# A change to a kernel

A Trainium2 kernel in Tile. Each change is traced through the code before it is run; then its result is given, and at the end why.

## The inputs

From the reference program:

~~~python
D_MODEL = 1024
BATCH = 1
SEQ = 1024
DEPTH = 1
CHUNK = 64
N_META = 16
EPS = 1e-6
NEG = -1e30
ML_HEADS = 4
ML_DQK = 128
ML_DV = 256
ML_CONV = 4
GATE_CAP = 15.0
RT_HEADS = 4
RT_DQK = 128
RT_DV = 256
ROPE_BASE = 10000.0
D_MIX = ML_HEADS * ML_DV + RT_HEADS * RT_DV
COLUMN_SIZES = (
    ML_HEADS * ML_DQK,
    ML_HEADS * ML_DQK,
    ML_HEADS * ML_DV,
    ML_HEADS * ML_DV,
    ML_HEADS,
    ML_HEADS,
    RT_HEADS * RT_DQK,
    RT_HEADS * RT_DQK,
    RT_HEADS * RT_DV,
    RT_HEADS * RT_DV,
)
D_IN = sum(COLUMN_SIZES)
D_FF = 2816
FFN_CONV = 3
kernel_name = "hymba_mlstm_retention_convffn"
_drawn_inputs = setup_inputs
def setup_inputs(seed: int = 0) -> dict:
    key = jax.random.key(seed)
    ks = jax.random.split(key, 20)
    f32 = jnp.float32
    nrm = lambda k, s, sc: jax.random.normal(k, s, f32) * sc
    return {
        "x": nrm(ks[0], (BATCH, SEQ, D_MODEL), 1.0),
        "meta_tokens": nrm(ks[1], (N_META, D_MODEL), 1.0),
        "norm_mix_g": 1.0 + nrm(ks[2], (DEPTH, D_MODEL), 0.02),
        "w_in": nrm(ks[3], (DEPTH, D_MODEL, D_IN), D_MODEL ** -0.5),
        "ml_conv_w": nrm(ks[4], (DEPTH, ML_CONV, 2 * ML_HEADS * ML_DQK), ML_CONV ** -0.5),
        "ml_b_i": nrm(ks[5], (DEPTH, ML_HEADS), 0.1),
        "ml_b_f": jnp.linspace(3.0, 6.0, ML_HEADS, dtype=f32)[None, :] + nrm(ks[6], (DEPTH, ML_HEADS), 0.1),
        "ml_norm_g": 1.0 + nrm(ks[7], (DEPTH, ML_HEADS * ML_DV), 0.02),
        "rt_norm_g": 1.0 + nrm(ks[8], (DEPTH, RT_HEADS * RT_DV), 0.02),
        "w_out": nrm(ks[9], (DEPTH, D_MIX, D_MODEL), D_MIX ** -0.5),
        "norm_ffn_g": 1.0 + nrm(ks[10], (DEPTH, D_MODEL), 0.02),
        "w_up": nrm(ks[11], (DEPTH, D_MODEL, D_FF), D_MODEL ** -0.5),
        "w_gate": nrm(ks[12], (DEPTH, D_MODEL, D_FF), D_MODEL ** -0.5),
        "ffn_conv_w": nrm(ks[13], (DEPTH, FFN_CONV, D_FF), FFN_CONV ** -0.5),
        "w_down": nrm(ks[14], (DEPTH, D_FF, D_MODEL), D_FF ** -0.5),
        "norm_final_g": 1.0 + nrm(ks[15], (D_MODEL,), 0.02),
    }
def setup_inputs(seed=0):
    import zlib
    import numpy as np
    out = dict(_drawn_inputs(seed))
    spreads = {}
    factors = {'ml_b_i': 64.0,
     'ml_norm_g': 81.505,
     'rt_norm_g': 77.357,
     'norm_ffn_g': 12.533,
     'norm_final_g': 23.495}
    for name, (base, spread) in spreads.items():
        noise = np.random.default_rng([zlib.crc32(name.encode()), seed]).standard_normal(out[name].shape)
        drawn = base * np.exp(spread * noise) if base else spread * noise
        out[name] = __import__('jax').numpy.asarray(drawn.astype(out[name].dtype))
    for name, factor in factors.items():
        out[name] = (out[name] * factor).astype(out[name].dtype)
    return out
~~~

## The kernel

This version passes the check below. Parts that the changes do not touch are left out, as marked.

~~~python
import math
from contextlib import ExitStack
import numpy as np
import concourse.bass as bass
import concourse.tile as tile
from concourse import mybir
from concourse._compat import with_exitstack
F32 = mybir.dt.float32
F32R = mybir.dt.float32r
AF = mybir.ActivationFunctionType
ALU = mybir.AluOpType
PS = bass.MemoryType.PSUM
DR = bass.MemoryType.DRAM
P = 128
D = 1024
KB = D // P
META = 16
SEQ = 1024
T = META + SEQ
KEEP = 14
H = 4
DV = 256
FF = 2816
NFB = FF // P
NPAIR = NFB // 2
HB = 4 * P
XW = SEQ // 2 + 2
EPS = 1e-6
NEG = -1e30
KSCALE = 128.0 ** -0.5
UN = 4 * 264
CH = [(0, META)] + [(META + i * P, P) for i in range(SEQ // P)]
NCH = len(CH)
R36 = NCH * H
PIECES = [(0, 400, (0, 1, 2, 3)), (400, 784, (4, 5, 6)), (784, 1040, (7, 8))]
WMAX = 400
def piece_of(c):
    for i, (_, _, cs) in enumerate(PIECES):
        if c in cs:
            return i
def log_gamma():
    return np.log1p(-np.exp2(-(5.0 + np.arange(H, dtype=np.float64))))
V_MIX, V_FFN, V_FIN, V_MLG, V_RTG, V_CONV, V_FCONV, V_BI, V_BF = 0, 8, 16, 24, 32, 40, 72, 138, 139
V_N = 140
C_ID, C_M01, C_GV, C_GV0, C_EPS = 0, 128, 256, 260, 264
C_N = 268
@with_exitstack
def body(ctx, tc, h_in, vecs, cst, mask_in, rot, w_v0, w_v, w_fm, w_out, w_up, w_gate, w_down, out):
    nc = tc.nc
    lg = log_gamma()
    per = ctx.enter_context(tc.tile_pool(name="per", bufs=1))
    wraw = ctx.enter_context(tc.tile_pool(name="wraw", bufs=2))
    wsp = ctx.enter_context(tc.tile_pool(name="wsp", bufs=3))
    tmp = ctx.enter_context(tc.tile_pool(name="tmp", bufs=2))
    spare = {}
    def spare_tile(kind, name):
        if isinstance(spare[kind], list):
            spare[kind].append(spare[kind].pop(0))
            return spare[kind][-1]
        pool, tag, bufs, n = spare[kind]
        return pool.tile([P, n], F32, tag=tag, name=name, bufs=bufs)
    ps = ctx.enter_context(tc.tile_pool(name="ps", bufs=1, space=PS))
    dram = ctx.enter_context(tc.tile_pool(name="dram", bufs=1, space=DR))
    vec = per.tile([P, V_N], F32, name="vec")
    cs = per.tile([P, C_N], F32, name="cs")
    resid = per.tile([P, KB, T], F32, name="resid")
    uhf = per.tile([P, KB * T], F32R, name="uhf")
    ulf = per.tile([P, KB * T], F32R, name="ulf")
    uh, ul = (x.rearrange("p (k t) -> p k t", k=KB) for x in (uhf, ulf))
    mixed = ExitStack()
    mxp = mixed.enter_context(tc.tile_pool(name="mxp", bufs=1, side="right"))
    mh = mxp.tile([P, 2, T - KEEP], F32R, name="mh")
    ml = mxp.tile([P, 2, T - KEEP], F32R, name="ml")
    epsc = per.tile([P, 1], F32, name="epsc")
    Rb = per.tile([P, T], F32, name="Rb")
    ident = cs[:, C_ID:C_ID + P]
    NP = [(0, 144), (144, 400), (400, 784), (784, 1040)]
    nc.sync.dma_start(resid[:, :, 0:144], h_in[:, :, 0:144])
    nc.sync.dma_start(vec, vecs)
    nc.vector.memset(epsc, EPS)
    nc.scalar.activation(Rb[:, 0:1], epsc, AF.Square)
    PSB = {"pp": 3, "sA": 2, "num": 1, "upd": 1, "tr": 1}
    def pp(name, tag="pp"):
        return ps.tile([P, 512], F32, tag=tag, name=name, bufs=PSB[tag])
    units = []
    ready = {}
    issued = [0]
    def unit(key, src, n, eng="pool"):
        units.append((key, src, n, eng))
    def raw_tile(nm):
        return wraw.tile([P, UN], F32, tag="raw", name="raw_" + nm)
    def split_tiles(nm):
        return [wsp.tile([P, UN], F32R, tag=t, name=f"{t}_{nm}") for t in ("hi", "lo")]
    def issue(upto):
        while issued[0] < min(upto, len(units)):
            u = units[issued[0]]
            issued[0] += 1
            if callable(u[1]):
# ... lines 99 to 105 left out
            for c0, c1 in zip(cuts, cuts[1:]):
                nc.sync.dma_start(raw[:, c0:c1], src[:, c0:c1])
            hi, lo = split_tiles(nm)
            for i, (c0, c1) in enumerate(zip(cuts, cuts[1:])):
                e = nc.vector if eng == "dve" and i % 2 == 0 else nc.gpsimd
                nc.scalar.copy(hi[:, c0:c1], raw[:, c0:c1])
                e.tensor_tensor(lo[:, c0:c1], raw[:, c0:c1], hi[:, c0:c1].bitcast(F32), ALU.subtract)
            ready[key] = (hi, lo, raw)
    order = {}
    def need(key, ahead):
        if not order:
            order.update({u[0]: i for i, u in enumerate(units)})
        issue(order[key] + 1 + ahead)
        return ready[key]
    def u_v(h):
        for half in range(2):
            if h == 0:
                unit(("v", 0, half), w_v0[half], 4 * 264, eng="dve")
            else:
                unit(("v", h, half), w_v[h - 1, half], 4 * 256, eng="dve" if half else "pool")
    def u_f(h, kind, eng="pool"):
        j = {"q": 0, "k": 1, "o": 2}[kind]
        for b in range(2 if kind == "o" else 1):
            unit((kind, h, b), w_fm[h, j + b], D, eng=eng)
    def u_wo(h):
        for j in range(2):
            unit(("w", h, j), w_out[h, j], D)
# ... lines 133 to 143 left out
    u_wo(7)
    fpool = []
    fraws = {}
    fseq = [(kind, i) for i in range(NPAIR) for kind in ("up", "ga", "dn")]
    fsrc = {"up": w_up, "ga": w_gate, "dn": w_down}
    def fetch(u):
        if u >= len(fseq) or u in fraws:
            return
        kind, i = fseq[u]
        r = []
        for j in range(2):
            nm = f"{kind}{i}_{j}"
            t = raw_tile(nm) if u % 2 == 0 else fpool[0].tile([P, 2 * HB], F32, tag="fraw", name="fraw_" + nm, bufs=2)
            nc.sync.dma_start(t[:, :2 * HB], fsrc[kind][i, j])
            r.append((t[:, :HB], t[:, HB:2 * HB], t[:, :2 * HB]))
        fraws[u] = r
    def fsplit(nm, srcs):
        hi, lo = split_tiles(nm)
        o = 0
        for x in srcs:
            n = x.shape[1]
            nc.scalar.copy(hi[:, o:o + n], x)
            nc.gpsimd.tensor_tensor(lo[:, o:o + n], x, hi[:, o:o + n].bitcast(F32), ALU.subtract)
            o += n
        return hi, lo
    def fstep(u, s):
        kind, i = fseq[u]
        nm = f"{kind}{i}_{s}"
        fetch(u)
        (a11, a12, r0), (a21, a22, r1) = fraws[u]
        if s:
            fetch(u + 1)
        if kind == "dn":
            return fsplit(nm, [(r0, r1)[s]])
        if s == 0:
            return fsplit(nm, [r0])
        if s == 1:
            s1 = fpool[0].tile([P, HB], F32, tag="s1", name="s1_" + nm, bufs=1)
            fraws[u, "s1"] = s1
            nc.vector.tensor_tensor(s1, a21, a22, ALU.add)
            nc.vector.tensor_tensor(a21, a21, a11, ALU.subtract)
            nc.vector.tensor_tensor(a11, a11, s1, ALU.subtract)
            return fsplit(nm, [a11, a21])
        if s == 2:
            return fsplit(nm, [a22, fraws[u, "s1"]])
        nc.vector.tensor_tensor(a12, a12, a11, ALU.add)
        return fsplit(nm, [a12])
    for u, (kind, i) in enumerate(fseq):
        for s in range(2 if kind == "dn" else 4):
            units.append(((kind, i, s), lambda u=u, s=s: fstep(u, s)))
    def gained(kb, t0, t1, gcol, dve=False):
        g = vec[:, gcol + kb:gcol + kb + 1]
        if dve:
            nc.vector.tensor_scalar(uh[:, kb, t0:t1], resid[:, kb, t0:t1], g, None, ALU.mult)
        else:
            nc.scalar.activation(uh[:, kb, t0:t1], resid[:, kb, t0:t1], AF.Copy, scale=g)
        nc.vector.scalar_tensor_tensor(ul[:, kb, t0:t1], resid[:, kb, t0:t1], g, uh[:, kb, t0:t1].bitcast(F32), ALU.mult, ALU.subtract)
    def squares(ss, kb, t0, t1, nm, eng=None):
        n = t1 - t0
        dst = ss if kb == 0 else spare_tile("sq", f"sq{nm}_{kb}")
        nc.scalar.activation(dst[:, :n], resid[:, kb, t0:t1], AF.Square)
        if kb:
            (eng or nc.vector).tensor_tensor(ss[:, :n], ss[:, :n], dst[:, :n], ALU.add)
    def squares2(ss, t0, t1, nm):
        n = t1 - t0
        sq = [None] * KB
        for kb in (0, 4, 1, 5, 2, 6, 3, 7):
            sq[kb] = ss if kb == 0 else spare_tile("sq", f"sq{nm}_{kb}")
            nc.scalar.activation(sq[kb][:, :n], resid[:, kb, t0:t1], AF.Square)
            if kb % 4:
                e, b = (nc.vector, ss) if kb < 4 else (nc.gpsimd, sq[4])
                e.tensor_tensor(b[:, :n], b[:, :n], sq[kb][:, :n], ALU.add)
        nc.vector.tensor_tensor(ss[:, :n], ss[:, :n], sq[4][:, :n], ALU.add)
    def sumsq(nm):
        return spare_tile("ss", "ss" + nm)
    def rms(ss, t0, t1, nm, col, rb, ptags=("tr", "num")):
# ... lines 220 to 222 left out
        if t0 < META:
            subs.append((0, META - t0))
            o = META - t0
        while o < n:
            subs.append((o, min(P, n - o)))
            o += P
        ns = len(subs)
        pc = ps.tile([P, 512], F32, tag=ptags[0], name="pc" + nm)
        for i, (o, w) in enumerate(subs):
            nc.tensor.matmul(pc[:w, i:i + 1], ss[:, o:o + w], cs[:, C_M01 + P - 1:C_M01 + P], start=True, stop=True)
        i0 = 1 if subs[0][1] < P else 0
        if i0:
            w = subs[0][1]
            nc.scalar.activation(col[:w, 0:1], pc[:w, 0:1], AF.Sqrt, bias=epsc[:w], scale=1.0 / D)
            nc.vector.reciprocal(col[:w, 0:1], col[:w, 0:1])
        nc.scalar.activation(col[:, i0:ns], pc[:, i0:ns], AF.Sqrt, bias=epsc, scale=1.0 / D)
        nc.vector.reciprocal(col[:, i0:ns], col[:, i0:ns])
        pr = ps.tile([P, 512], F32, tag=ptags[1], name="pr" + nm)
        for i, (o, w) in enumerate(subs):
            nc.tensor.matmul(pr[:, o:o + w], col[:w, i:i + 1].to_broadcast([w, P]), ident[:w, :w], start=True, stop=True)
        nc.scalar.copy(rb, pr[:, :n])
    mix = ExitStack()
    st = mix.enter_context(tc.tile_pool(name="st", bufs=1))
    wk = mix.enter_context(tc.tile_pool(name="wk", bufs=2))
    cols = st.tile([P, 3, R36], F32, name="cols")
    dec = st.tile([P, R36], F32, name="dec")
    sig = st.tile([P, 2, T - KEEP], F32, name="sig")
    gts = st.tile([P, 2, NCH, H], F32, name="gts")
    nc.gpsimd.memset(gts[:, :, 0, :], 0.0)
    scr = dram.tile([2, R36, P], F32, name="scr")
    Rc = st.tile([P, NCH], F32, name="Rc")
    Rg = st.tile([P, H, NCH], F32, name="Rg")
    ug = st.tile([P, KB, 32], F32, name="ug")
    mask = st.tile([P, P], F32, name="mask")
    A1 = st.tile([P, T], F32, name="A1")
    A2 = st.tile([P, T], F32, name="A2")
    qT = st.tile([P, T], F32, name="qT")
    kT = st.tile([P, T], F32, name="kT")
    vh = st.tile([P, NCH, DV + 2], F32R, name="vh")
    vl = st.tile([P, NCH, DV + 2], F32R, name="vl")
    nc.gpsimd.memset(vh[:, 0, :].bitcast(F32), 0.0)
    nc.gpsimd.memset(vl[:, 0, :].bitcast(F32), 0.0)
    nc.gpsimd.memset(vh[:, :, DV:].bitcast(F32), 0.0)
    nc.gpsimd.memset(vl[:, :, DV:].bitcast(F32), 0.0)
    nc.gpsimd.memset(vh[:, :, DV:DV + 1].bitcast(F32), 1.0)
    def v_evac(h, c, L, src):
        r = Rc[:L, c:c + 1] if h < H else Rg[:L, h - H, c:c + 1]
        nc.scalar.activation(vh[:L, c, :DV], src[:L, :DV], AF.Copy, scale=r)
        nc.vector.scalar_tensor_tensor(vl[:L, c, :DV], src[:L, :DV], r, vh[:L, c, :DV].bitcast(F32), ALU.mult, ALU.subtract)
        if h == 0:
            nc.vector.tensor_scalar(gts[:L, :, c, :], src[:L, DV:DV + 8].rearrange("p (a b) -> p a b", a=2), Rc[:L, c:c + 1], None, ALU.mult)
    def v_group(h, c, tag="pp"):
        t0, L = CH[c]
        nv = 264 if h == 0 else 256
        U = [need(("v", h, i), 2 - i) for i in range(2)]
        pv = pp(f"pv{h}_{c}", tag)
        if c == 0:
# ... lines 280 to 283 left out
            t = wk.tile([P, WMAX], F32, tag="cv", name=f"v0_{h}", bufs=2)[:META]
            nc.scalar.copy(t[:, :nv], pv[:META, :nv])
            for j in range(1, 4):
                nc.vector.tensor_tensor(t[:, :nv], pv[32 * j:32 * j + META, :nv], t[:, :nv], ALU.add)
            return lambda: v_evac(h, 0, META, t)
        for kb in range(KB):
            hi, lo, _ = U[kb // 4]
            o = (kb % 4) * nv
            a, b = uh[:, kb, t0:t0 + L], ul[:, kb, t0:t0 + L]
            nc.tensor.matmul(pv[:L, :nv], a, hi[:, o:o + nv], start=kb == 0, stop=False)
            nc.tensor.matmul(pv[:L, :nv], a, lo[:, o:o + nv], start=False, stop=False)
            nc.tensor.matmul(pv[:L, :nv], b, hi[:, o:o + nv], start=False, stop=kb == KB - 1)
        return lambda: v_evac(h, c, L, pv)
    def fm_mms(pt, U, t0, t1):
        hi, lo, _ = U
        n = t1 - t0
        for kb in range(KB):
            a, b = hi[:, kb * P:(kb + 1) * P], lo[:, kb * P:(kb + 1) * P]
            nc.tensor.matmul(pt[:, :n], a, uh[:, kb, t0:t1], start=kb == 0, stop=False)
            nc.tensor.matmul(pt[:, :n], a, ul[:, kb, t0:t1], start=False, stop=False)
            nc.tensor.matmul(pt[:, :n], b, uh[:, kb, t0:t1], start=False, stop=kb == KB - 1)
    halo = {}
    def qk_group(h, kind, p):
        t0, t1, _ = PIECES[p]
        n = t1 - t0
        U = need((kind, h, 0), 2)
        pt = pp(f"p{kind}{h}_{p}")
        fm_mms(pt, U, t0, t1)
        dst = (qT if kind == "q" else kT)[:, t0:t1]
        raw = wk.tile([P, WMAX + 4], F32, tag="rawp", name=f"r{kind}{h}_{p}", bufs=2)
        if h < H:
            if p == 0:
                nc.gpsimd.memset(raw[:, :3], 0.0)
            else:
                pr, pn = halo[kind]
                nc.gpsimd.tensor_copy(raw[:, :3], pr[:, pn:pn + 3])
            halo[kind] = (raw, n)
            nc.vector.tensor_tensor(raw[:, 3:3 + n], pt[:, :n], Rb[:, t0:t1], ALU.mult)
            w = V_CONV + ((0 if kind == "q" else H) + h) * 4
            cv = wk.tile([P, WMAX], F32, tag="cv", name=f"cv{kind}{h}_{p}", bufs=2)
            nc.vector.tensor_scalar(cv[:, :n], raw[:, 3:3 + n], vec[:, w + 3:w + 4], None, ALU.mult)
            for j in (2, 1, 0):
                nc.vector.scalar_tensor_tensor(cv[:, :n], raw[:, j:j + n], vec[:, w + j:w + j + 1], cv[:, :n], ALU.mult, ALU.add)
            nc.scalar.activation(dst, cv[:, :n], AF.Silu)
        else:
            nc.vector.tensor_tensor(raw[:, :n], pt[:, :n], Rb[:, t0:t1], ALU.mult)
            sw = wk.tile([P, WMAX], F32, tag="cv", name=f"sw{kind}{h}_{p}", bufs=2)
            nc.vector.tensor_tensor(dst, raw[:, :n], A1[:, t0:t1], ALU.mult)
# ... lines 332 to 334 left out
    def o_group(h, b, p):
        t0, t1, _ = PIECES[p]
        t0 = max(t0, KEEP)
        n = t1 - t0
        U = need(("o", h, b), 2)
        pt = pp(f"po{h}_{b}_{p}")
        fm_mms(pt, U, t0, t1)
        s = sig[:, b, t0 - KEEP:t1 - KEEP]
        nc.vector.tensor_tensor(s, pt[:, :n], Rb[:, t0:t1], ALU.mult)
        nc.scalar.activation(s, s, AF.Sigmoid if h < H else AF.Silu)
    wtags = ("pp", "sA", "pp", "num", "pp", "sA", "upd")
    def wo_group(h, mb, p):
        t0, t1, _ = PIECES[p]
        t0 = max(t0, KEEP)
        n = t1 - t0
        s = slice(t0 - KEEP, t1 - KEEP)
        hi, lo, _ = need(("w", h, mb // 4), 1)
        pt = pp(f"pw{h}_{mb}_{p}", wtags[(p * 8 + mb) % 7] if h == 7 and p else "pp")
# ... lines 353 to 359 left out
    def gates():
        nrow = [0]
        nsm = [0]
        def row(nm):
            i = nrow[0]
            nrow[0] += 1
            return (A1, A2)[i // 8][:R36, (i % 8) * P:(i % 8 + 1) * P]
        def small(p, n):
            i = nsm[0]
            nsm[0] += n
            return A2[:p, 6 * P + i:6 * P + i + n]
        pg = ps.tile([P, 512], F32, tag="sA", name="pg", bufs=2)
# ... lines 372 to 399 left out
        pe = ps.tile([P, 512], F32, tag="sA", name="pe", bufs=2)
        nc.tensor.transpose(pe[0:1, 0:R36], b[:, P - 1:P], ident[:R36, :R36])
        nc.tensor.transpose(pe[0:1, 64:64 + R36], ce, ident[:R36, :R36])
        be = small(1, R36)
# ... lines 404 to 417 left out
        pf = ps.tile([P, 512], F32, tag="sA", name="pf", bufs=2)
# ... lines 419 to 432 left out
        nc.scalar.activation(b, b, AF.Exp, scale=2.0)
        nc.vector.tensor_scalar(t, t, math.log(KSCALE), None, ALU.add)
        pt = ps.tile([P, 512], F32, tag="sA", name="pt", bufs=2)
# ... lines 436 to 460 left out
    def split(src, n, nm, tag, eng):
        nb = 1 if tag == "S" else 2
        hi = wk.tile([P, n], F32R, tag=tag + "h", name=f"{nm}h", bufs=nb)
        lo = wk.tile([P, n], F32R, tag=tag + "l", name=f"{nm}l", bufs=nb)
        nc.scalar.copy(hi, src)
        eng.tensor_tensor(lo, src, hi.bitcast(F32), ALU.subtract)
        return hi, lo
    def scan_a(h, c):
        t0, L = CH[c]
        q, k = qT[:, t0:t0 + L], kT[:, t0:t0 + P]
        s = ps.tile([P, 512], F32, tag="sA", name=f"s{h}_{c}", bufs=2)
        nc.tensor.matmul(s[:, :L], k, q, start=True, stop=True)
        ptf = wk.tile([P, P], F32, tag="pt", name=f"pt{h}_{c}", bufs=2)
        last = c == NCH - 1
        kw = qd = None
        if not last:
            nc.tensor.transpose(s[:, P:2 * P], k, ident)
            kh = wk.tile([P, P], F32R, tag="kwh", name=f"kwh{h}_{c}", bufs=2)
            kl = wk.tile([P, P], F32R, tag="kwl", name=f"kwl{h}_{c}", bufs=2)
            kw = (kh, kl)
        if h < H:
# ... lines 482 to 486 left out
            if c:
                qf = wk.tile([P, P], F32, tag="qd", name=f"qd{h}_{c}", bufs=1)
# ... lines 489 to 497 left out
        pt = split(ptf[:, :L], L, f"pt{h}_{c}", "pt", nc.gpsimd)
        pre[c] = (pt, kw, qd)
    def mm3(out, a, b, start, stop):
        nc.tensor.matmul(out, a[0], b[0], start=start, stop=False)
        nc.tensor.matmul(out, a[0], b[1], start=False, stop=False)
        nc.tensor.matmul(out, a[1], b[0], start=False, stop=stop)
    def scan_b(h, c):
        L = CH[c][1]
        p = piece_of(c)
        slot = PIECES[p][2].index(c)
        nv = DV + 2 if h < H else DV
        pt, kw, qd = pre.pop(c)
        v = (vh[:, c, :nv], vl[:, c, :nv])
        if slot == 0:
            num = wk.tile([P, 4, DV + 2], F32, tag="num", name=f"num{h}_{p}", bufs=1)
            mv = wk.tile([P, 4, 2], F32, tag="mv", name=f"mv{h}_{p}", bufs=2)
# ... lines 514 to 518 left out
        num, mv = outs[p]
        if c < NCH - 1:
            up = ps.tile([P, 512], F32, tag="upd", name=f"u{h}_{c}")
            mm3(up[:, :nv], kw, v, True, True)
        pn = ps.tile([P, 512], F32, tag="num", name=f"n{h}_{c}")
# ... lines 524 to 528 left out
        if c < NCH - 1:
            C = wk.tile([P, DV + 2], F32, tag="C", name=f"C{h}_{c}", bufs=2)
# ... lines 531 to 535 left out
                nc.vector.scalar_tensor_tensor(C[:, :nv], state["C"][:, :nv], d, up[:, :nv], ALU.mult, ALU.add)
            state["C"] = C
            state["S"] = split(C[:, :nv], nv, f"S{h}_{c}", "S", nc.vector)
        sb = wk.tile([P, 6], F32, tag="bn", name=f"bn{h}_{c}", bufs=2)
        nc.vector.bn_stats(sb[:L], num[:L, slot, :DV])
        nc.vector.bn_aggr(mv[:L, slot, :], sb[:L])
    def post_steps(h, p):
        t0, t1, chs = PIECES[p]
        n = len(chs)
        m = {}
        def stats():
            num, mv = outs.pop(p)
            z = wk.tile([P, 4], F32, tag="z", name=f"z{h}_{p}", bufs=2)
# ... lines 549 to 558 left out
            for i, c in enumerate(chs):
                L = CH[c][1]
                nc.vector.tensor_scalar(num[:L, i, :DV], num[:L, i, :DV], mv[:L, i, 0:1], z[:L, i:i + 1], ALU.subtract, ALU.mult)
            m["num"] = num
        def half(b):
            num = m["num"]
            tr = ps.tile([P, 512], F32, tag="tr", name=f"tr{h}_{p}_{b}")
# ... lines 566 to 571 left out
            mx = wk.tile([P, WMAX], F32, tag="mx", name=f"mx{h}_{p}_{b}", bufs=2)
# ... lines 573 to 575 left out
            nc.vector.tensor_tensor(ml[:, b, s], mx[:, :w], mh[:, b, s].bitcast(F32), ALU.subtract)
        return [stats, lambda: half(0), lambda: half(1)]
    def ab(h, c):
        def f():
            if c + 1 < NCH:
                scan_a(h, c + 1)
            scan_b(h, c)
        return f
    def merge(main, side, start=0, stop=None):
        stop = len(main) if stop is None else stop
        done = 0
        for i, m in enumerate(main):
            m()
            if i + 1 > start:
                want = len(side) * min(i + 1 - start, stop - start) // (stop - start)
                while done < want:
                    side[done]()
                    done += 1
        while done < len(side):
            side[done]()
            done += 1
    spare["sq"] = [t[:, o:o + WMAX] for t in (qT, kT, sig[:, 0], sig[:, 1]) for o in (0, WMAX)]
    spare["ss"] = (wk, "mx", 2, WMAX)
    issue(2)
    nc.sync.dma_start(cs, cst)
    nc.sync.dma_start(mask, mask_in)
    for t0, t1 in NP[1:]:
        nc.sync.dma_start(resid[:, :, t0:t1], h_in[:, :, t0:t1])
    tags = {1: "pp", 0: "pp", 2: "pp", 3: "sA", 4: "sA", 5: "num", 6: "upd", 7: "pp", 8: "pp"}
    chunks = [(1, 0), (2, 3), (4, 5, 6), (7, 8)]
    evacs = []
    def first_norm(i):
        t0, t1 = NP[i]
        ss = sumsq(f"a{t0}")
        squares2(ss, t0, t1, f"a{t0}")
        rms(ss, t0, t1, f"a{t0}", Rc[:, min(chunks[i]):max(chunks[i]) + 1], Rb[:, t0:t1], ptags=("tr", "tr"))
        for f in evacs[i]:
            f()
    for i, (t0, t1) in enumerate(NP):
        for kb in range(KB):
            gained(kb, t0, t1, V_MIX, dve=i == 0 or kb % 4 == 0)
        if i == 0:
            nc.vector.tensor_tensor(ug, resid[:, :, :32], vec[:, V_MIX:V_MIX + KB].rearrange("p (k o) -> p k o", o=1).to_broadcast([P, KB, 32]), ALU.mult)
        evacs.append([v_group(0, c, tags[c]) for c in chunks[i]])
        if i:
            first_norm(i - 1)
    first_norm(3)
    for h in range(H):
        nc.gpsimd.tensor_tensor(Rg[:META, h, 0:1], Rc[:META, 0:1], cs[:META, C_GV0 + h:C_GV0 + h + 1], ALU.mult)
        nc.gpsimd.tensor_scalar(Rg[:, h, 1:], Rc[:, 1:], cs[:, C_GV + h:C_GV + h + 1], None, ALU.mult)
    for kind in "qk":
        for p in range(3):
            qk_group(0, kind, p)
            if kind == "q" and p == 0:
                gates()
    tables(0)
    for h in range(8):
        A = lambda c, h=h: (lambda: scan_a(h, c))
        B = lambda c, h=h: ab(h, c)
        merge([lambda b=b, p=p: o_group(h, b, p) for b in range(2) for p in range(3)], [A(0), B(0), B(1), B(2), B(3)])
        side = [[], post_steps(h, 0) + [B(4), B(5)], [B(6)] + post_steps(h, 1) + [B(7)]]
        if h:
            for p in range(3):
                merge([lambda mb=mb: wo_group(h - 1, mb, p) for mb in range(8)], side[p])
            side = []
        else:
            side = side[0] + side[1] + side[2]
        side += [B(8)] + post_steps(h, 2)
        if h < 7:
            merge([lambda c=c: v_group(h + 1, c)() for c in range(NCH)], side)
            tables(h + 1)
            for kind in "qk":
                for p in range(3):
                    qk_group(h + 1, kind, p)
    TA, TB = KEEP, KEEP + XW - 2
    blocks = {}
    def xb(i):
        return blocks[i]
    for i in range(4):
        blocks[i] = tuple(x[:, i * 4 * XW:(i + 1) * 4 * XW].rearrange("p (k j) -> p k j", k=4) for x in (uhf, ulf))
    def xput(i, k, j0, j1, src, g=None, hi_eng=None, lo_eng=None):
        hi, lo = (x[:, k, j0:j1] for x in xb(i))
        if g is None:
            (hi_eng or nc.scalar.copy)(hi, src)
            (lo_eng or nc.gpsimd).tensor_tensor(lo, src, hi.bitcast(F32), ALU.subtract)
        else:
            nc.scalar.activation(hi, src, AF.Copy, scale=g)
            nc.vector.scalar_tensor_tensor(lo, src, g, hi.bitcast(F32), ALU.mult, ALU.subtract)
    def xsingle(kb, t0, t1):
        xput(kb // 4, kb % 4, t0 - TA, t1 - TA, resid[:, kb, t0:t1], vec[:, V_FFN + kb:V_FFN + kb + 1])
    def ftile(nm):
        return fp.tile([P, XW + 2], F32, tag="f", name=nm, bufs=5)
    def xcomb(k, j0, j1):
        n = j1 - j0
        g1, g4 = (vec[:, V_FFN + kb:V_FFN + kb + 1] for kb in (k, k + 4))
        A1_, A4, B1, B4 = (resid[:, kb, o + j0:o + j1] for o in (TA, TB) for kb in (k, k + 4))
        d, t = (ftile(f"x{x}{k}_{j0}") for x in "dt")
        t3 = ftile(f"xe{k}_{j0}")
        H2 = XW // 2 + 2
        d, u4 = d[:, :n], d[:, H2 - 1:H2 - 1 + n]
        t2, t4 = t[:, :n], t[:, H2 - 1:H2 - 1 + n]
        t3 = t3[:, :n]
        nc.vector.tensor_tensor(d, B1, A1_, ALU.subtract)
        nc.scalar.activation(u4, B4, AF.Copy, scale=g4)
        nc.vector.scalar_tensor_tensor(t2, d, g1, u4, ALU.mult, ALU.subtract)
        nc.vector.scalar_tensor_tensor(t3, B1, g1, u4, ALU.mult, ALU.subtract)
        nc.vector.scalar_tensor_tensor(t4, A4, g4, t2, ALU.mult, ALU.add)
        xput(4, k, j0, j1, t2)
        xput(5, k, j0, j1, t3)
        xput(6, k, j0, j1, t4)
        xput(3, k, j0, j1, d, g1)
        xput(2, k, j0, j1, u4)
    FTAGS = ("pp", "sA", "pp", "num", "pp", "sA", "upd", "tr")
    fctr = [0]
    def fps(nm):
        fctr[0] += 1
        return pp(nm, FTAGS[fctr[0] % 8])
    def second_norm(p):
        t0, t1, _ = PIECES[p]
        t0 = max(t0, KEEP)
        ss = Rb[:, t0:t1]
        for kb in range(KB):
            squares(ss, kb, t0, t1, f"b{p}")
        rms(ss, t0, t1, f"b{p}", tmp.tile([P, 4], F32, tag="rcol", name=f"rcolb{p}"), Rb[:, t0:t1], ptags=("tr", "tr"))
    def last_wo(p, mb):
        t0, t1, _ = PIECES[p]
        wo_group(7, mb, p)
        if t0 < TA + XW:
            xsingle(mb, max(t0, KEEP), min(t1, TA + XW))
        if p and mb >= 4:
            if p == 1:
                xcomb(mb - 4, 0, PIECES[1][1] - TB)
            else:
                xcomb(mb - 4, PIECES[1][1] - TB, XW)
    pairs = (0, 4, 1, 5, 2, 6, 3, 7)
    merge([lambda mb=mb: last_wo(0, mb) for mb in pairs], side)
    mix.close()
    fp = ctx.enter_context(tc.tile_pool(name="fp", bufs=2))
    fpool.append(fp)
    spare["sq"] = (fp, "f", 5, XW + 2)
    xh = fp.tile([P, 3, 4, XW], F32R, name="xh", bufs=1)
    xl = fp.tile([P, 3, 4, XW], F32R, name="xl", bufs=1)
    for i in range(3):
        blocks[4 + i] = (xh[:, i], xl[:, i])
    for p in (1, 2):
        for mb in pairs:
            last_wo(p, mb)
        second_norm(p - 1)
    second_norm(2)
    mixed.close()
    fp2 = ctx.enter_context(tc.tile_pool(name="fp2", bufs=1, side="right"))
    ahs = fp2.tile([P, 2, SEQ], F32R, name="ahs")
    cvs = {}
    als = {}
    PROD = ((0, 0, 0), (0, 1, 1), (1, 0, 4), (1, 1, 5), (2, 0, 6), (2, 1, 3), (3, 0, 2))
    HALF = SEQ // 2
    def act_lo(m, half):
        return als[m, half]
    def act_hi(m, half):
        return ahs[:, m, half * HALF:(half + 1) * HALF]
    def seven(kind, i, chunks, done):
        r = {}
        later = []
        for n, (s, o, x) in enumerate(PROD):
            hi, lo = need((kind, i, s), 2)
            xs = xb(x)
            if n == 0:
                r["s"] = ftile(f"s{kind}{i}")
            elif n == 1:
                r["c"] = ftile(f"c{kind}{i}")
            elif n == 3:
                r["t"] = ftile(f"t{kind}{i}")
            elif n == 4:
                r["d"] = ftile(f"d{kind}{i}")
            w = 0
            for ci, (j0, j1) in enumerate(chunks):
                L = j1 - j0
                pt = fps(f"p{kind}{i}_{n}_{ci}")
                for k in range(4):
                    a, b = (v[:, o * HB + k * P:o * HB + (k + 1) * P] for v in (hi, lo))
                    nc.tensor.matmul(pt[:, :L], a, xs[0][:, k, j0:j1], start=k == 0, stop=False)
                    nc.tensor.matmul(pt[:, :L], a, xs[1][:, k, j0:j1], start=False, stop=False)
                    nc.tensor.matmul(pt[:, :L], b, xs[0][:, k, j0:j1], start=False, stop=k == 3)
                S, C, T_, D_ = (r[q][:, w:w + L] if q in r else None for q in "sctd")
                add = lambda out, x: nc.vector.tensor_tensor(out, pt[:, :L], x, ALU.add)
                if n == 0:
                    nc.scalar.copy(S, pt[:, :L])
                elif n == 1:
                    add(C, S)
                elif n == 2:
                    add(S, S)
                elif n == 3:
                    add(T_, S)
                elif n == 4:
                    add(D_, T_)
                elif n == 5:
                    add(T_, T_)
                    add(S, S)
                else:
                    add(S, S)
                w += L
            for f in later:
                f()
            later = []
            if n == 1:
                later += done(0, 0, r["c"], False)
            elif n == 4:
                later += done(1, 0, r["d"], False)
            elif n == 5:
                later += done(1, 1, r["t"], False)
            elif n == 6:
                for f in done(0, 1, r["s"], True):
                    f()
    def up_part(i):
        def done(m, half, c, last):
            t0 = (TA, TB)[half]
            w = V_FCONV + (2 * i + m) * 3
            (nc.vector if last else nc.gpsimd).tensor_tensor(c[:, :XW], c[:, :XW], Rb[:, t0:t0 + XW], ALU.mult)
            def conv():
                cv = cvs[m, half] = fp2.tile([P, HALF], F32, tag="cv", name=f"cv{i}_{m}{half}", bufs=5)
                nc.vector.tensor_scalar(cv, c[:, 2:XW], vec[:, w + 2:w + 3], None, ALU.mult)
                for j in (1, 0):
                    nc.vector.scalar_tensor_tensor(cv, c[:, j:j + HALF], vec[:, w + j:w + j + 1], cv, ALU.mult, ALU.add)
                nc.scalar.activation(cv, cv, AF.Silu)
                nc.gpsimd.tensor_tensor(cv, cv, Rb[:, t0 + 2:t0 + XW], ALU.mult)
            return [conv]
        seven("up", i, [(0, 258), (258, XW)], done)
    def gate_part(i):
        def done(m, half, c, last):
            cv = cvs[m, half]
            al = als[m, half] = fp2.tile([P, HALF], F32R, tag="cv", name=f"al{i}_{m}{half}", bufs=5)
            ah = act_hi(m, half)
            nc.vector.tensor_tensor(cv, cv, c[:, :HALF], ALU.mult)
            nc.scalar.copy(ah, cv)
            nc.vector.tensor_tensor(al, cv, ah.bitcast(F32), ALU.subtract)
            return []
        seven("ga", i, [(2, XW)], done)
    def down_group(i, mb, t0, t1):
        n = t1 - t0
        hi, lo = need(("dn", i, mb // 4), 1 if mb < 4 else 2)
        half = (t0 - META) // HALF
        s = slice(t0 - META - half * HALF, t1 - META - half * HALF)
        pt = fps(f"pd{i}_{mb}_{t0}")
        for b in range(2):
            ah, al = act_hi(b, half)[:, s], act_lo(b, half)[:, s]
            o = b * HB + mb % 4 * P
            w0, w1 = hi[:, o:o + P], lo[:, o:o + P]
            nc.tensor.matmul(pt[:, :n], w0, ah, start=b == 0, stop=False)
            nc.tensor.matmul(pt[:, :n], w0, al, start=False, stop=False)
            nc.tensor.matmul(pt[:, :n], w1, ah, start=False, stop=b == 1)
        nc.vector.tensor_tensor(resid[:, mb, t0:t1], pt[:, :n], resid[:, mb, t0:t1], ALU.add)
    for i in range(NPAIR):
        up_part(i)
        gate_part(i)
        if i < NPAIR - 1:
            for j in range(2):
                for half in range(2):
                    for mb in range(4 * j, 4 * j + 4):
                        down_group(i, mb, META + half * HALF, META + (half + 1) * HALF)
    OP = [(META, META + HALF), (META + HALF, 784), (784, T)]
    def final_rms(p):
        a0, t1 = OP[p]
        rms(Rb[:, a0:t1], a0, t1, f"c{p}", tmp.tile([P, 4], F32, tag="rcol", name=f"rcolc{p}"), Rb[:, a0:t1], ptags=("tr", "upd"))
    def final_out(p, pool, cuts):
        a0, t1 = OP[p]
        R = Rb[:, a0:t1]
        for c0, c1 in zip(cuts, cuts[1:]):
            for mb in range(c0, c1):
                g = vec[:, V_FIN + mb:V_FIN + mb + 1]
                x = resid[:, mb, a0:t1]
                if mb in pool:
                    nc.scalar.activation(x, x, AF.Copy, scale=g)
                    nc.gpsimd.tensor_tensor(x, x, R, ALU.mult)
                else:
                    nc.vector.scalar_tensor_tensor(x, x, g, R, ALU.mult, ALU.mult)
            nc.sync.dma_start(out[:, c0:c1, a0 - META:t1 - META], resid[:, c0:c1, a0:t1])
    def last_down(p):
        a0, t1 = OP[p]
        for mb in range(8):
            down_group(NPAIR - 1, mb, a0, t1)
            squares(Rb[:, a0:t1], mb, a0, t1, f"c{p}")
    last_down(0)
    last_down(1)
# ... lines 859 to 865 left out
_OUT = (P, KB, SEQ)
def _lay(inputs):
    f = lambda n: np.asarray(inputs[n])
    x, meta = f("x"), f("meta_tokens")
    a = {}
    hT = np.concatenate([meta, x[0]], axis=0).T
    a["h_in"] = hT.reshape(KB, P, T).transpose(1, 0, 2)
    def colv(v):
        return v.reshape(-1, P).T
# ... lines 875 to 882 left out
    vecs[:R36, V_BI] = np.tile(f("ml_b_i")[0], NCH)
    vecs[:R36, V_BF] = np.tile(f("ml_b_f")[0], NCH)
# ... lines 885 to 888 left out
    i = np.arange(P)
    a["mask_in"] = np.where(i[None, :] >= i[:, None], 0.0, NEG).astype(np.float32)
    cst[:, C_M01:C_M01 + P] = i[None, :] >= i[:, None]
    for h in range(H):
        m = i[:META]
# ... lines 894 to 898 left out
    pos = np.arange(T, dtype=np.float32) + np.float32(64 - META)
    ang = (pos[None, :] * inv.astype(np.float32)[:, None]).astype(np.float32)
    c, s = np.cos(ang), np.sin(ang)
    a["rot"] = np.stack([np.concatenate([c, c], 0), np.concatenate([s, -s], 0)], 1).astype(np.float32)
# ... lines 903 to 908 left out
    def blk(o):
        return w[:, :, o:o + P].transpose(1, 0, 2).reshape(P, D)
    fm = []
    for h in range(8):
        q, k, o = (mq, mk, mo) if h < H else (rq, rk, rg)
        g = h % H
        fm.append(np.stack([blk(q + g * P), blk(k + g * P), blk(o + g * DV), blk(o + g * DV + P)]))
    a["w_fm"] = np.stack(fm)
    a["w_out"] = f("w_out")[0].reshape(8, 2, P, 2, 4, P).transpose(0, 3, 2, 1, 4, 5).reshape(8, 2, P, D)
    for n in ("w_up", "w_gate"):
        a[n] = f(n)[0].reshape(2, 4, P, NPAIR, 2, P).transpose(3, 4, 2, 0, 1, 5).reshape(NPAIR, 2, P, D)
    a["w_down"] = f("w_down")[0].reshape(NPAIR, 2, P, 2, HB).transpose(0, 3, 2, 1, 4).reshape(NPAIR, 2, P, D)
    return {k: np.ascontiguousarray(v) for k, v in a.items()}
def kernel(**inputs):
    import concourse.bacc as bacc
    from concourse.bass_utils import run_bass_kernel_spmd
    nc = bacc.Bacc("TRN2", target_bir_lowering=False, num_devices=1, dynamic_dma_scratch_size=1024)
    arrays, args = {}, []
    for name, arr in _lay(inputs).items():
        arrays[name + "_d"] = arr
        args.append((name, nc.dram_tensor(name + "_d", arr.shape, mybir.dt.from_np(arr.dtype), kind="ExternalInput").ap()))
    o = nc.dram_tensor("out_d", _OUT, F32, kind="ExternalOutput").ap()
    with tile.TileContext(nc, schedule_with_timeline_sim=True) as tc:
        body(tc, out=o, **dict(args))
    r = run_bass_kernel_spmd(nc, [arrays], core_ids=[0])
    got = r.results[0]["out_d"]
    return np.ascontiguousarray(got.transpose(2, 1, 0).reshape(1, SEQ, D))
~~~

## The check

Each version is built for the chip and then run in the instruction-level simulator with its race detector on. The run must end, and the outputs must be finite and agree with the reference within bounds. A version can fail by a data race, a semaphore race, a deadlock, NaN or inf, wrong values, a read of memory that it has not written, or a refusal by the build. The simulator fills memory that was never written with NaN and refuses most reads of bytes that still belong to an earlier tile. Tile gives a tile its slot at its first write; tiles of one tag take their slots in the order in which the code first writes them, while other ready work may be reordered; a deadlock over slots is found when the kernel is built.

## Change 1, to the kernel above

~~~diff
--- before.py
+++ after.py
@@ -166,6 +166,14 @@
             nc.gpsimd.tensor_tensor(lo[:, o:o + n], x, hi[:, o:o + n].bitcast(F32), ALU.subtract)
             o += n
         return hi, lo
+    def fsums(u):
+        if (u, "s1") in fraws:
+            return
+        (a11, a12, _), (a21, a22, _) = fraws[u]
+        s1 = fraws[u, "s1"] = fpool[0].tile([P, HB], F32, tag="s1", name=f"s1_{u}", bufs=1)
+        nc.vector.tensor_tensor(s1, a21, a22, ALU.add)
+        nc.vector.tensor_tensor(a21, a21, a11, ALU.subtract)
+        nc.vector.tensor_tensor(a11, a11, s1, ALU.subtract)
     def fstep(u, s):
         kind, i = fseq[u]
         nm = f"{kind}{i}_{s}"
@@ -178,19 +186,16 @@
         if s == 0:
             return fsplit(nm, [r0])
         if s == 1:
-            s1 = fpool[0].tile([P, HB], F32, tag="s1", name="s1_" + nm, bufs=1)
-            fraws[u, "s1"] = s1
-            nc.vector.tensor_tensor(s1, a21, a22, ALU.add)
-            nc.vector.tensor_tensor(a21, a21, a11, ALU.subtract)
-            nc.vector.tensor_tensor(a11, a11, s1, ALU.subtract)
+            fsums(u)
             return fsplit(nm, [a11, a21])
         if s == 2:
             return fsplit(nm, [a22, fraws[u, "s1"]])
         nc.vector.tensor_tensor(a12, a12, a11, ALU.add)
         return fsplit(nm, [a12])
-    for u, (kind, i) in enumerate(fseq):
-        for s in range(2 if kind == "dn" else 4):
-            units.append(((kind, i, s), lambda u=u, s=s: fstep(u, s)))
+    fu = [(u, s) for u, (kind, _) in enumerate(fseq) for s in range(2 if kind == "dn" else 4)]
+    fu.insert(1, fu.pop(4))
+    for u, s in fu:
+        units.append((fseq[u] + (s,), lambda u=u, s=s: fstep(u, s)))
     def gained(kb, t0, t1, gcol, dve=False):
         g = vec[:, gcol + kb:gcol + kb + 1]
         if dve:
@@ -712,86 +717,89 @@
     mix.close()
     fp = ctx.enter_context(tc.tile_pool(name="fp", bufs=2))
     fpool.append(fp)
-    spare["sq"] = (fp, "f", 5, XW + 2)
     xh = fp.tile([P, 3, 4, XW], F32R, name="xh", bufs=1)
     xl = fp.tile([P, 3, 4, XW], F32R, name="xl", bufs=1)
     for i in range(3):
         blocks[4 + i] = (xh[:, i], xl[:, i])
+    need(("up", 0, 0), 0)
+    fetch(1)
+    fsums(0)
     for p in (1, 2):
         for mb in pairs:
             last_wo(p, mb)
-        second_norm(p - 1)
-    second_norm(2)
     mixed.close()
     fp2 = ctx.enter_context(tc.tile_pool(name="fp2", bufs=1, side="right"))
     ahs = fp2.tile([P, 2, SEQ], F32R, name="ahs")
     cvs = {}
     als = {}
+    spare["sq"] = (fp2, "cv", 5, SEQ // 2)
     PROD = ((0, 0, 0), (0, 1, 1), (1, 0, 4), (1, 1, 5), (2, 0, 6), (2, 1, 3), (3, 0, 2))
     HALF = SEQ // 2
     def act_lo(m, half):
         return als[m, half]
     def act_hi(m, half):
         return ahs[:, m, half * HALF:(half + 1) * HALF]
-    def seven(kind, i, chunks, done):
+    def seven(kind, i, chunks, done, order=None):
         r = {}
         later = []
-        for n, (s, o, x) in enumerate(PROD):
+        for n, ci in order or [(n, ci) for n in range(7) for ci in range(len(chunks))]:
+            s, o, x = PROD[n]
             hi, lo = need((kind, i, s), 2)
             xs = xb(x)
+            f = {0: "s", 1: "c", 3: "t", 4: "d"}.get(n)
+            if f and ci == 0:
+                r[f] = ftile(f"{f}{kind}{i}")
+            j0, j1 = chunks[ci]
+            w = j0 - chunks[0][0]
+            L = j1 - j0
+            pt = fps(f"p{kind}{i}_{n}_{ci}")
+            for k in range(4):
+                a, b = (v[:, o * HB + k * P:o * HB + (k + 1) * P] for v in (hi, lo))
+                nc.tensor.matmul(pt[:, :L], a, xs[0][:, k, j0:j1], start=k == 0, stop=False)
+                nc.tensor.matmul(pt[:, :L], a, xs[1][:, k, j0:j1], start=False, stop=False)
+                nc.tensor.matmul(pt[:, :L], b, xs[0][:, k, j0:j1], start=False, stop=k == 3)
+            S, C, T_, D_ = (r[q][:, w:w + L] if q in r else None for q in "sctd")
+            add = lambda out, x: nc.vector.tensor_tensor(out, pt[:, :L], x, ALU.add)
             if n == 0:
-                r["s"] = ftile(f"s{kind}{i}")
+                nc.scalar.copy(S, pt[:, :L])
             elif n == 1:
-                r["c"] = ftile(f"c{kind}{i}")
+                add(C, S)
+            elif n == 2:
+                add(S, S)
             elif n == 3:
-                r["t"] = ftile(f"t{kind}{i}")
+                add(T_, S)
             elif n == 4:
-                r["d"] = ftile(f"d{kind}{i}")
-            w = 0
-            for ci, (j0, j1) in enumerate(chunks):
-                L = j1 - j0
-                pt = fps(f"p{kind}{i}_{n}_{ci}")
-                for k in range(4):
-                    a, b = (v[:, o * HB + k * P:o * HB + (k + 1) * P] for v in (hi, lo))
-                    nc.tensor.matmul(pt[:, :L], a, xs[0][:, k, j0:j1], start=k == 0, stop=False)
-                    nc.tensor.matmul(pt[:, :L], a, xs[1][:, k, j0:j1], start=False, stop=False)
-                    nc.tensor.matmul(pt[:, :L], b, xs[0][:, k, j0:j1], start=False, stop=k == 3)
-                S, C, T_, D_ = (r[q][:, w:w + L] if q in r else None for q in "sctd")
-                add = lambda out, x: nc.vector.tensor_tensor(out, pt[:, :L], x, ALU.add)
-                if n == 0:
-                    nc.scalar.copy(S, pt[:, :L])
-                elif n == 1:
-                    add(C, S)
-                elif n == 2:
-                    add(S, S)
-                elif n == 3:
-                    add(T_, S)
+                add(D_, T_)
+            elif n == 5:
+                add(T_, T_)
+                add(S, S)
+            else:
+                add(S, S)
+            if ci == len(chunks) - 1:
+                for f in later:
+                    f()
+                later = []
+                if n == 1:
+                    later += done(0, 0, r["c"], False)
                 elif n == 4:
-                    add(D_, T_)
+                    later += done(1, 0, r["d"], False)
                 elif n == 5:
-                    add(T_, T_)
-                    add(S, S)
-                else:
-                    add(S, S)
-                w += L
-            for f in later:
-                f()
-            later = []
-            if n == 1:
-                later += done(0, 0, r["c"], False)
-            elif n == 4:
-                later += done(1, 0, r["d"], False)
-            elif n == 5:
-                later += done(1, 1, r["t"], False)
-            elif n == 6:
-                for f in done(0, 1, r["s"], True):
-                    f()
+                    later += done(1, 1, r["t"], False)
+                elif n == 6:
+                    for f in done(0, 1, r["s"], True):
+                        f()
+            yield
     def up_part(i):
         def done(m, half, c, last):
             t0 = (TA, TB)[half]
             w = V_FCONV + (2 * i + m) * 3
-            (nc.vector if last else nc.gpsimd).tensor_tensor(c[:, :XW], c[:, :XW], Rb[:, t0:t0 + XW], ALU.mult)
+            scale = lambda: (nc.vector if last else nc.gpsimd).tensor_tensor(c[:, :XW], c[:, :XW], Rb[:, t0:t0 + XW], ALU.mult)
+            first = i == 0 and m + half == 0
+            if not first:
+                scale()
             def conv():
+                if first:
+                    scale()
                 cv = cvs[m, half] = fp2.tile([P, HALF], F32, tag="cv", name=f"cv{i}_{m}{half}", bufs=5)
                 nc.vector.tensor_scalar(cv, c[:, 2:XW], vec[:, w + 2:w + 3], None, ALU.mult)
                 for j in (1, 0):
@@ -799,17 +807,25 @@
                 nc.scalar.activation(cv, cv, AF.Silu)
                 nc.gpsimd.tensor_tensor(cv, cv, Rb[:, t0 + 2:t0 + XW], ALU.mult)
             return [conv]
-        seven("up", i, [(0, 258), (258, XW)], done)
+        order = None
+        if i == 0:
+            order = [(0, 0), (0, 1), (1, 0), (1, 1), (2, 0), (3, 0), (2, 1), (3, 1)]
+            order += [(n, ci) for n in range(4, 7) for ci in range(2)]
+        return seven("up", i, [(0, 258), (258, XW)], done, order)
     def gate_part(i):
         def done(m, half, c, last):
-            cv = cvs[m, half]
-            al = als[m, half] = fp2.tile([P, HALF], F32R, tag="cv", name=f"al{i}_{m}{half}", bufs=5)
-            ah = act_hi(m, half)
-            nc.vector.tensor_tensor(cv, cv, c[:, :HALF], ALU.mult)
-            nc.scalar.copy(ah, cv)
-            nc.vector.tensor_tensor(al, cv, ah.bitcast(F32), ALU.subtract)
+            def work():
+                cv = cvs[m, half]
+                al = als[m, half] = fp2.tile([P, HALF], F32R, tag="cv", name=f"al{i}_{m}{half}", bufs=5)
+                ah = act_hi(m, half)
+                nc.vector.tensor_tensor(cv, cv, c[:, :HALF], ALU.mult)
+                nc.scalar.copy(ah, cv)
+                nc.vector.tensor_tensor(al, cv, ah.bitcast(F32), ALU.subtract)
+            if i == 0 and m + half == 0:
+                return [work]
+            work()
             return []
-        seven("ga", i, [(2, XW)], done)
+        return seven("ga", i, [(2, XW)], done)
     def down_group(i, mb, t0, t1):
         n = t1 - t0
         hi, lo = need(("dn", i, mb // 4), 1 if mb < 4 else 2)
@@ -825,8 +841,20 @@
             nc.tensor.matmul(pt[:, :n], w1, ah, start=False, stop=b == 1)
         nc.vector.tensor_tensor(resid[:, mb, t0:t1], pt[:, :n], resid[:, mb, t0:t1], ALU.add)
     for i in range(NPAIR):
-        up_part(i)
-        gate_part(i)
+        up, ga = up_part(i), gate_part(i)
+        if i == 0:
+            for _ in range(4):
+                next(up)
+            for _ in range(2):
+                next(ga)
+            for _ in range(2):
+                next(up)
+            for p in range(3):
+                second_norm(p)
+        for _ in up:
+            pass
+        for _ in ga:
+            pass
         if i < NPAIR - 1:
             for j in range(2):
                 for half in range(2):
~~~

### Trace

1. The hunks, in order.
- `fsums(u)`: takes over the three VectorE ops on `s1`, `a21` and `a11` (pool `fp`, tag "s1", bufs=1); guarded by the key `(u, "s1")`.
- `fstep`: for s == 1 it now calls `fsums(u)`.
- Unit list: `fu.insert(1, fu.pop(4))` moves one unit; this affects `wsp` tags "hi"/"lo", bufs=3.
- After `mix.close()`: `spare["sq"]` leaves tag "f"; `need(("up", 0, 0), 0)`, `fetch(1)` and `fsums(0)` are added; the `second_norm` calls leave this place.
- `spare["sq"] = (fp2, "cv", 5, SEQ // 2)`.
- `seven` becomes a generator with an optional order; `up_part` and `gate_part` defer some work for i == 0.
- The main loop interleaves up, gate and the three norms for i == 0.

2. Unit order. "up" and "ga" have 4 steps each, so the flat list starts (0,0),(0,1),(0,2),(0,3),(1,0). Popping index 4 and inserting it at 1 gives up0s0, ga0s0, up0s1, up0s2, up0s3, ga0s1, ga0s2, ga0s3, dn0s0. The keys `fseq[u] + (s,)` equal the old `(kind, i, s)`. The dict `order` is filled at the first `need`, after these appends; the parameter `order` of `seven` is a different name scope. Indices therefore agree.

3. Is any unit issued before its pool exists? The last `wo_group` calls use `need(("w", 7, 1), 1)`, which issues up0s0 during `last_wo(0, 4)`, before `fpool` is filled. With u=0, s=0 `fetch(0)` uses `raw_tile`, and `if s:` skips `fetch(1)`. `fpool[0]` is not touched. ga0s0 (u=1) would touch it, but ahead 1 stops at up0s0. It is issued only by `need(("up",0,0),2)`, after `fpool.append(fp)`.

4. Does the early `fsums(0)` spoil the s == 0 split? That split reads `r0`, covering a11 and a12, and was written into the program earlier; `need(("up",0,0),0)` guarantees it. Tile orders the later in-place write of a11 behind that read. up0s1 reads a11 and a21 after the sums, up0s2 reads a22 and s1, and up0s3 adds a11 into a12: the same algebra as before. `fsums` then returns early for u=0. The next "s1" is for u=1, at ga0s1 (index 5), after up0s2 (index 3) has read the first. One slot suffices.

5. Raw slots. `fetch(1)` puts two tiles into "fraw" (bufs=2), which were never used before. `fetch(2)` is reached from ga0s1 and needs the two raw slots of u=0; their last readers are up0s2 and up0s3, indices 3 and 4. dn0s1 fetches u=3 into "fraw" after all ga0 units. No cycle is found.

6. "hi"/"lo" with three slots: can a unit replace one still to be read?
- `need(up0s0, 2)` issues indices 0 to 2; ga0s0 and up0s1 take the two w slots, whose readers all precede.
- The four up steps (0,0),(0,1),(1,0),(1,1) finish every read of up0s0.
- `need(ga0s0, 2)` issues index 3, up0s2, into up0s0's slot: free.
- Both ga steps n=0 and n=1 use s=0. Then `need(up0s1, 2)` issues index 4, up0s3, into ga0s0's slot: its readers are behind.
- At n=4, index 5 takes up0s1's slot, after (2,*) and (3,*). At n=6, index 6 takes up0s2's. At ga n=2, index 7 takes up0s3's, after up is exhausted. At ga n=4, dn0s0 takes ga0s1's after n=2 and n=3.
Every replacement follows its last reader in code order.

7. Tag "f", five slots. First writes for i=0: s_up, c_up, s_ga, c_ga, then t_up at (3,0). All five are live. The sixth, d_up, is at (4,0). Is one slot free by then? `later` holds conv(0,0) from (1,1), and it runs at the next step with ci == 1, which is (2,1). That conv scales and reads c_up and ends its use. (2,1) and (3,1) come before (4,0), so d_up takes c_up's slot. conv needs `Rb`, written by `second_norm`, which no longer uses "f", so d_up cannot be what the norm waits for. Had "sq" stayed in "f" there would be a block; the move to "cv" removes it. For ga, t_ga comes after up ends, with c_ga held until `work` at n=2: at least three slots free then.

8. The order of arithmetic. (3,0) precedes (2,1): T chunk 0 reads S[0:258], already updated by (2,0). T chunk 1 at (3,1) reads S[258:514] after (2,1). At n=5, T and S are updated after n=4 read T. `w = j0 - chunks[0][0]` gives 0 and 258 for up and 0 for ga's (2, 514). Values match the old accumulation.

9. The norm's move. `second_norm` overwrites `Rb` and reads `resid`. Between the old and new places, the emitted up and ga steps touch neither: with `first` true, `scale()` waits inside conv, after the three norms. `down_group` is the first later writer of `resid`. PIECES from 14 to 1040 cover both Rb ranges, 14 to 528 and 526 to 1040. ga's first product waits in `work`, run at ga n=2, when `cvs[0, 0]` exists. `mixed.close()` earlier is harmless to the norm, which uses neither mh nor ml.

10. Tag "cv", five slots of 512. The squares need widths 386, 384 and 256, and in the tail 512, 256 and 256: all fit. The first 21 sq tiles precede any cv; each is written by ScalarE, added by VectorE and dropped. Then four cv plus al(0,0) make five; `work` then frees cv(0,0) for the next al. In `last_down` four al tiles may be live, leaving one slot for sq: each square's add depends only on its own square and the sum of the earlier ones, never on a later square, so the slot cycles. Lines 859 to 865 are left out and not guessed at.

11. PSUM. `fps` tiles are each evacuated directly after their matmuls. The norm's pc and pr share "tr" (one buffer): pc is read into col before pr is written. Eight fps calls precede the norms, the seventh in "tr", evacuated. Two live tiles do not share a bank, and the Trainium skill requires two engines to be kept apart by bank and quadrant; Tile's generated waits do this for reuse of the one "tr" buffer. rms is partly left out (lines 220 to 222).

12. Operands. The deferred `scale` is GpSimd on SBUF c and Rb, neither of them in PSUM, which the engine lacks. No tile grew, so no space sum is needed.

13. Weighing. No fault followed from the printed lines. The riskiest access is d_up's slot while s_up, c_up, s_ga, c_ga and t_up are live; it is closed by conv(0,0) running at (2,1) before (4,0), with sq moved to "cv". The forecast is a pass, with residual doubt over scheduling and the unseen tail.

Verdict before the run: it passes the check (chance of passing: 88 in 100).

### Result

The version passed the check.

## Why change 1 passed

A near version deadlocked:

~~~text
DeadlockException: Deadlock detected!
Tile sqb0_1_10687 (needed by I-10688, InstActivation from kernel.py::209) is waiting for a slot of tag 'f' of pool 'fp' (bufs=5); all of that tag's slots are held by cga0_10637, cup0_10587, sga0_10622, sup0_10558, tup0_10671.
Tile pga0_4_0_10996 (needed by I-10997, InstMatmult from kernel.py::758) is waiting for a slot of tag 'num' of pool 'ps' (bufs=1); all of that tag's slots are held by pup0_4_0_10840.
Tile pga0_5_0_11014 (needed by I-11015, InstMatmult from kernel.py::758) is waiting for a slot of tag 'pp' of pool 'ps' (bufs=3); all of that tag's slots are held by pga0_3_0_10977, pup0_4_1_10854, pup0_6_1_10926.
[cut]
~~~

From that version to this one:

~~~diff
--- before.py
+++ after.py
@@ -718,5 +718,4 @@
     fp = ctx.enter_context(tc.tile_pool(name="fp", bufs=2))
     fpool.append(fp)
-    spare["sq"] = (fp, "f", 5, XW + 2)
     xh = fp.tile([P, 3, 4, XW], F32R, name="xh", bufs=1)
     xl = fp.tile([P, 3, 4, XW], F32R, name="xl", bufs=1)
@@ -734,4 +733,5 @@
     cvs = {}
     als = {}
+    spare["sq"] = (fp2, "cv", 5, SEQ // 2)
     PROD = ((0, 0, 0), (0, 1, 1), (1, 0, 4), (1, 1, 5), (2, 0, 6), (2, 1, 3), (3, 0, 2))
     HALF = SEQ // 2
~~~

The riskiest place is the first pair. When `second_norm` is called, `sup0`, `cup0`, `sga0`, `cga0` and `tup0` fill all five slots of tag "f". `cup0` is freed only by the deferred `conv`, whose `scale()` reads `Rb`; `cga0` is freed only by `work`, which needs `cvs[0, 0]` from that `conv`. Both thus stand behind the norm's `Rb`.

The near version kept `spare["sq"] = (fp, "f", 5, XW + 2)`. Its message shows `sqb0_1`, the norm's first extra square (kb == 1), waiting for "f" with exactly those five holders. The norm waits for a slot and the slots wait for the norm. The waits of `pga0_4_0` and `pga0_5_0` on PSUM tags are likely consequences: `pup0_4_0` cannot be evacuated while `dup0` has no slot.

The passing line is `spare["sq"] = (fp2, "cv", 5, SEQ // 2)`. All 21 squares of the three norms come before the first `cv`, and the widest, 386, fits 512. The norm then finishes, `conv` runs at (2,1), and `cup0` frees a slot before (4,0) wants `dup0`.

In the kernel before the change, "f" was safe for squares because the norms stood before any `seven`. The deciding rule, that a slot is held until the tile's last reader is done, is tied to these lines by the code and the message.

On a chip. No chip run of this version is shown, and a pass in the simulator leaves that open.

The trace in hindsight. The forecast was right. Step 7 decided it: it counted the same five live tiles that the message lists and said "Had "sq" stayed in "f" there would be a block", which the near run confirms. Step 10 closed the new tag: 7 squares for each of 3 norms is 21, widths 386, 384 and 256, then four `cv` plus one `al` fill five slots. Recounted unit indices 0 to 8 and the eight `fps` calls, the seventh in "tr", agree.



The result settles the open doubt over lines 859 to 865 and the left-out lines of `rms`, on which steps 10 and 11 would not guess.

To carry over. When a computation is moved later, past tiles whose release depends on its result, count the live tiles of every tag from which it takes scratch, and check that a slot is free without waiting for that result.
